# A change to a kernel

A Trainium2 kernel in Tile. Each change is traced through the code before it is run; then its result is given, and at the end why.

## The inputs

From the reference program:

~~~python
D_MODEL = 1024
BATCH = 1
SEQ = 512
DEPTH = 2
RG_WIDTH = D_MODEL // 2
RG_BLOCKS = 8
RG_BLOCK = RG_WIDTH // RG_BLOCKS
CONV_WIDTH = 4
RG_C = 8.0
GLA_HEADS = 4
GLA_VDIM = D_MODEL // 2
GLA_KDIM = GLA_VDIM // 2
GLA_HK = GLA_KDIM // GLA_HEADS
GLA_HV = GLA_VDIM // GLA_HEADS
GLA_LOWRANK = 16
GLA_GATE_TAU = 16.0
GLA_CHUNK = 64
EVEN_IN = 2 * RG_WIDTH + 2 * GLA_KDIM + 2 * GLA_VDIM + GLA_LOWRANK
MIX_WIDTH = RG_WIDTH + GLA_VDIM
FOX_HEADS = 16
FOX_HD = D_MODEL // FOX_HEADS
FOX_BLOCK = 128
ODD_IN = 4 * D_MODEL + FOX_HEADS
D_FF = 4 * D_MODEL
N_EVEN = (DEPTH + 1) // 2
N_ODD = DEPTH // 2
ALPHA = (2 * DEPTH) ** 0.25
BETA = (8 * DEPTH) ** -0.25
LN_EPS = 1e-5
RMS_EPS = 1e-6
kernel_name = "hybrid_rglru_gla_fox_deepnorm_adaln"
~~~

The reference program's inputs, by name, type and shape:

~~~text
x: float32 [1, 512, 1024]
c: float32 [1, 1024]
ada_w: float32 [2, 2, 1024, 3072]
ada_b: float32 [2, 2, 3072]
ln_g: float32 [2, 2, 1024]
ln_b: float32 [2, 2, 1024]
ev_w_in: float32 [1, 1024, 2576]
ev_conv_w: float32 [1, 4, 512]
ev_conv_b: float32 [1, 512]
ev_rg_wa: float32 [1, 8, 64, 64]
ev_rg_ba: float32 [1, 512]
ev_rg_wx: float32 [1, 8, 64, 64]
ev_rg_bx: float32 [1, 512]
ev_rg_lam: float32 [1, 512]
ev_gla_w_up: float32 [1, 16, 256]
ev_gla_b_up: float32 [1, 256]
ev_gla_norm_g: float32 [1, 512]
ev_w_out: float32 [1, 1024, 1024]
od_w_in: float32 [1, 1024, 4112]
od_b_f: float32 [1, 16]
od_q_norm_g: float32 [1, 64]
od_k_norm_g: float32 [1, 64]
od_w_out: float32 [1, 1024, 1024]
mlp_w1: float32 [2, 1024, 4096]
mlp_b1: float32 [2, 4096]
mlp_w2: float32 [2, 4096, 1024]
mlp_b2: float32 [2, 1024]
~~~

## The kernel

This version passes the check below. Parts that the changes do not touch are left out, as marked.

~~~python
import math
from contextlib import ExitStack
import concourse.bass as bass
import concourse.tile as tile
from concourse import mybir
from concourse.masks import make_identity
F32 = mybir.dt.float32
F32R = mybir.dt.float32r
BF16 = mybir.dt.bfloat16
I32 = mybir.dt.int32
AF = mybir.ActivationFunctionType
ALU = mybir.AluOpType
AX = mybir.AxisListType
PSUM = bass.MemoryType.PSUM
DRAM = bass.MemoryType.DRAM
P = 128
D = 1024
S = 512
NT = S // P
KC = D // P
DFF = 4096
ALPHA = (2 * 2) ** 0.25
LN_EPS = 1e-5
RMS_EPS = 1e-6
RSQRT_MAGIC = float(0x5F3759DF)
GK = 0.7978845608028654
GC = 0.044715
NEG = -3.0e38
W_BUFS = 4
WS_BUFS = 2
S2_BUFS = 42
PRED = mybir.dt.uint32
class InOrder:
    def __init__(self, tc, engine, dma=False):
        self._tc, self._engine, self._last, self._dma, self.on = tc, engine, None, dma, False
    def __getattr__(self, name):
        f = getattr(self._engine, name)
        def call(*a, **k):
            x = f(*a, **k)
            if (name == "dma_start") == self._dma:
                if self.on and self._last is not None:
                    self._tc.add_manual_dep(x.ins, self._last.ins.name, mybir.DependencyInfo(
                        mybir.DependencyClass.NoSync, mybir.DependencyReason.DATA), reason="program order")
                self._last = x
            return x
        return call
class Engines:
    def __init__(self, tc):
        nc = tc.nc
        self.sync = InOrder(tc, nc.sync, True)
        self.tensor, self.vector, self.scalar, self.gpsimd = [
            InOrder(tc, e) for e in (nc.tensor, nc.vector, nc.scalar, nc.gpsimd)]
    def order(self, which):
        for c, e in zip("tvsgy", (self.tensor, self.vector, self.scalar, self.gpsimd, self.sync)):
            e.on = c in which
class Trunk:
    def __init__(self, ctx, tc, ins, out):
# ... lines 58 to 60 left out
        pool = lambda name, bufs, **k: ctx.enter_context(tc.tile_pool(name=name, bufs=bufs, **k))
# ... lines 62 to 71 left out
    def ps(self, name="ps"):
        return self.psum.tile([P, 512], F32, tag="ps", name=name)
    def s2(self, name, dtype=F32):
        return self.sp.tile([P, S], dtype, tag="s2", name=name)
    def u8(self, name, dtype=F32R, shape=(4, S)):
        return self.up.tile([P, *shape], dtype, tag="u8", name=name)
    def setup(self):
        nc, i, c = self.nc, self.i, self.const
        self.ident = c.tile([P, P], F32, name="ident")
        make_identity(self.tc.nc, self.ident)
        self.ones = c.tile([P, P], F32, name="ones")
        nc.vector.memset(self.ones, 1.0)
        self.ones_r = c.tile([P, P], F32R, name="ones_r")
        nc.vector.tensor_copy(self.ones_r, self.ones)
        crow = c.tile([KC, P], F32, name="crow")
# ... lines 87 to 91 left out
        craw = c.tile([P, KC], F32, name="craw")
        nc.vector.tensor_copy(craw, pc[:, :KC])
        th = c.tile([P, KC], F32, name="cth")
        nc.scalar.activation(th, craw, AF.Tanh, scale=0.5)
        nc.vector.tensor_scalar(th, th, 0.5, 0.5, op0=ALU.mult, op1=ALU.add)
        self.cs = c.tile([P, KC], F32, name="cs")
        nc.vector.tensor_tensor(self.cs, th, craw, op=ALU.mult)
        self.shift, self.scale1 = {}, {}
        for n in range(4):
            self.shift[n] = c.tile([P, KC], F32, name=f"shift{n}")
            self.scale1[n] = c.tile([P, KC], F32, name=f"scale{n}")
        self.mod_d = {n: self.dram.tile([1, 2 * D], F32, name=f"modd{n}") for n in range(1, 4)}
        self.gate_d = {n: self.dram.tile([1, D], F32, name=f"gated{n}") for n in range(4)}
    def ada_bias(self):
        nc, i, c = self.nc, self.i, self.const
        raw = self.braw
        pt = self.ps()
        nc.tensor.transpose(pt[:, :96], raw[:96], self.ident[:96, :96])
        self.colB = c.tile([P, 96], F32, name="colB")
        nc.vector.tensor_copy(self.colB, pt[:, :96])
    def param_loads(self):
        nc, i = self.nc, self.i
        v = lambda a, s: a.rearrange(s, p=P)
        self.rawR, self.rawA = self.s2("rawR")[:, :P], self.s2("rawA")[:, :P]
        nc.gpsimd.memset(self.rawR, 0.0)
        r, L = 0, []
        load = lambda dst, src: L.append(lambda: nc.sync.dma_start(dst, src))
        for k, src in (
            (16, v(i["ev_conv_w"], "e j (c p) -> (e j c) p")),
# ... lines 121 to 137 left out
    def params(self):
        nc, c = self.nc, self.const
        pt = self.ps()
        nc.tensor.transpose(pt[:, :P], self.rawR, self.ident)
        nc.tensor.transpose(pt[:, P:2 * P], self.rawA, self.ident)
        self.colR = c.tile([P, 41], F32, name="colR")
        nc.vector.tensor_copy(self.colR, pt[:, :41])
        self.colA = c.tile([P, P], F32, name="colA")
        nc.vector.tensor_copy(self.colA, pt[:, P:2 * P])
        self.qg8 = c.tile([P, 1], F32, name="qg8")
        nc.vector.tensor_scalar(self.qg8, self.colR[:, 38:39], 0.125, None, op0=ALU.mult)
        self.hng = c.tile([P, 4], F32, name="hng")
        nc.vector.tensor_scalar(self.hng, self.colR[:, 34:38], 0.5, None, op0=ALU.mult)
        self.hba = c.tile([P, 4], F32, name="hba")
        nc.vector.tensor_scalar(self.hba, self.colR[:, 24:28], 0.5, None, op0=ALU.mult)
    def rg_decay(self):
        nc, c = self.nc, self.const
        lam = self.colR[:, 28:32]
        ab, e, s, s2, acc = [c.tile([P, 4], F32, name=f"lam{k}") for k in range(5)]
# ... lines 157 to 170 left out
        self.c8 = c.tile([P, 8], F32, name="c8")
# ... lines 172 to 176 left out
        tiles = {}
        def load(p):
            if p < len(pieces):
                n, cb, r2 = pieces[p]
                w = self.i["ada_w"][n // 2, n % 2]
                tiles[p] = []
                for q in range(2):
                    st = self.s2(f"ast{n}_{cb}_{r2}_{q}")
                    r = 2 * r2 + q
                    nc.sync.dma_start(st, w[r * P:r * P + P, cb * 512:cb * 512 + 512])
                    tiles[p].append(st)
        def halves(acc):
            hi, lo = self.s2("acch", F32R), self.s2("accl", F32R)
            nc.scalar.copy(hi, acc)
            nc.vector.tensor_tensor(lo, acc, hi.bitcast(F32), op=ALU.subtract)
            return hi, lo
# ... lines 193 to 238 left out
    def tick(self, k=1):
        for _ in range(k):
            for a in self.ada:
                next(a, None)
    def step(self, k=1):
        for _ in range(k):
            if self.later:
                self.later.pop(0)()
    def bc(self, src, name):
        t = []
        for h in range(2):
            x = self.s2(f"{name}_{h}")
            self.nc.sync.dma_start(x, src[:, h * 512:h * 512 + 512].broadcast_to([P, 512]))
            t.append(x)
        return t
    def plan_weights(self):
        i = self.i
        L = []
# ... lines 257 to 259 left out
        def out(w, n):
            for h in range(2):
                for b in range(2):
                    L.append(("half", w, h, b, n))
        def mlp(l):
            w1, w2 = i["mlp_w1"][l], i["mlp_w2"][l]
            up = lambda b: [("ch", w1, b * 512, 256), ("ch", w1, b * 512 + 256, 256)]
            dn = lambda b: [("rows", w2, b * 512, 2 * l + 1), ("rows", w2, b * 512 + 256, 2 * l + 1)]
            L.extend(up(0))
            for b in range(1, 8):
                L.extend(up(b) + dn(b - 1))
            L.extend(dn(7))
        self.wsmall = set()
        def alternate(n0):
            for q in range(n0, len(L)):
                if (q - n0) // 2 % 2:
                    self.wsmall.add(q)
# ... lines 277 to 280 left out
        win = i["od_w_in"][0]
        tok = lambda m, j: ("tok", win, m * D + j * 256)
        L += [tok(0, 0), tok(1, 0), tok(2, 0)]
        for j in range(1, 4):
# ... lines 285 to 292 left out
    def w_dma(self):
# ... lines 294 to 303 left out
        st = self.wp.tile([P, *shape], F32, tag="ws", bufs=WS_BUFS, name="ws")
# ... lines 305 to 307 left out
    def split(self, src, cols, small, eng=None):
# ... lines 309 to 312 left out
        for q in range(n):
# ... lines 314 to 319 left out
            else:
                hi, lo = [self.wp.tile([P, *shape], F32R, tag=x, name=x) for x in ("wh", "wl")]
# ... lines 322 to 326 left out
    def w_pre(self, eng=None):
        nc = self.nc
        if self.n_split >= len(self.wlist):
            return
        while self.n_dma < min(self.n_split + WS_BUFS, len(self.wlist)):
            self.w_dma()
        d = self.wlist[self.n_split]
        st = self.wstage.pop(self.n_split)
        kind = d[0]
        small = self.n_split in self.wsmall
        if kind == "ch":
            r = [self.split(st[:, :, m * P:m * P + P], P, small, eng) for m in range(d[3] // P)]
        elif kind == "tok":
            r = [x for h in range(2) for x in self.split(st[:, 4 * h:4 * h + 4, :], 256, small, eng)]
        elif kind == "half":
            g = self.gates[d[4]][d[2]]
            r = []
            for a in range(2):
                for k in range(2 * a, 2 * a + 2):
                    e = nc.vector if d[4] == 2 and k >= 0 else nc.gpsimd
                    e.tensor_tensor(st[:, k, :], st[:, k, :], g, op=ALU.mult)
                r += self.split(st[:, 2 * a:2 * a + 2, :], 512, small, eng)
        else:
            g = self.gates[d[3]]
            r = []
            for k in range(2):
                for h in range(2):
                    s = st[:, k, h * 512:h * 512 + 512]
                    nc.gpsimd.tensor_tensor(s, s, g[h], op=ALU.mult)
                r.append(self.split(st[:, k:k + 1], 512, small, eng))
        self.wready[self.n_split] = r
        self.n_split += 1
    def w_take(self):
        while self.n_split <= self.n_take:
            self.w_pre()
        r = self.wready.pop(self.n_take)
        self.n_take += 1
        return r
    def mm3(self, ps, terms, first=True, last=True):
        nc = self.nc
        n = len(terms)
        for k, (lh, ll, rh, rl) in enumerate(terms):
            nc.tensor.matmul(ps, lh, rh, start=(first and k == 0), stop=False)
            nc.tensor.matmul(ps, lh, rl, start=False, stop=False)
            nc.tensor.matmul(ps, ll, rh, start=False, stop=(last and k == n - 1))
    def uk(self, k, t0=0, t1=S):
        return (self.uh[k // 4][:, k % 4, t0:t1], self.ul[k // 4][:, k % 4, t0:t1])
    def proj_ch(self, ps, w, t0=0, t1=S):
        self.mm3(ps, [w[k] + self.uk(k, t0, t1) for k in range(KC)])
    def proj_late(self, ps, w, t0, t1):
        nc = self.nc
        for k in range(KC):
            u = self.uk(k, t0, t1)[0]
            nc.tensor.matmul(ps, w[k][0], u, start=(k == 0), stop=False)
            nc.tensor.matmul(ps, w[k][1], u, start=False, stop=False)
        for k in range(KC):
            nc.tensor.matmul(ps, w[k][0], self.uk(k, t0, t1)[1], start=False, stop=(k == KC - 1))
    def proj_tok(self, ps, w, t):
        self.mm3(ps, [self.uk(k, t * P, t * P + P) + w[k] for k in range(KC)])
    def new_u(self):
        self.uh = [self.u8(f"uh{k}") for k in range(2)]
        self.ul = [self.u8(f"ul{k}") for k in range(2)]
    def rsqrt(self, v, n):
        nc = self.nc
        sh = self.tiny.tile([P, n], I32, tag=f"rs_s{n}", name="rs_s")
        nc.vector.tensor_scalar(sh, v.bitcast(I32), 1, None, op0=ALU.logical_shift_right)
        yi = self.tiny.tile([P, n], I32, tag=f"rs_i{n}", name="rs_i")
        nc.vector.tensor_scalar(yi, sh, -1.0, RSQRT_MAGIC - 2.0 ** 31, op0=ALU.mult, op1=ALU.add)
        hv = self.tiny.tile([P, n], F32, tag=f"rs_h{n}", name="rs_h")
        nc.vector.tensor_scalar(hv, v, 0.5, None, op0=ALU.mult)
        y = self.tiny.tile([P, n], F32, tag=f"rs_y{n}", name="rs_y")
        t = self.tiny.tile([P, n], F32, tag=f"rs_t{n}", name="rs_t")
        cur = yi.bitcast(F32)
        for _ in range(3):
# ... lines 401 to 408 left out
    def stats(self, z):
        nc = self.nc
        st = self.tiny.tile([P, 2, 6], F32, tag="st", name="st")
        for h in range(2):
            nc.vector.bn_stats(st[:, h], z[h])
        mv = self.tiny.tile([P, 2], F32, tag="mv", name="mv")
        nc.vector.bn_aggr(mv, st)
        ve = self.tiny.tile([P, 1], F32, tag="ve", name="ve")
        nc.vector.tensor_scalar(ve, mv[:, 1:2], LN_EPS, None, op0=ALU.add)
        return mv[:, 0:1], self.rsqrt(ve, 1)
    def normalize(self, z):
        nc = self.nc
        mu, r = self.stats(z)
        nc.vector.tensor_scalar(z[0], z[0], mu, r, op0=ALU.subtract, op1=ALU.mult)
        nc.vector.tensor_scalar(z[1], z[1], mu, r, op0=ALU.subtract, op1=ALU.mult)
# ... lines 424 to 427 left out
            pt = self.ps("pt")
# ... lines 429 to 442 left out
    def mod_load(self, n):
        self.mod_rows = self.s2(f"modr{n}")[:16, :P]
        self.nc.sync.dma_start(self.mod_rows, self.mod_d[n].rearrange("o (r p) -> (o r) p", p=P))
    def fold(self, n):
        nc = self.nc
        pt = self.ps("pmod")
# ... lines 449 to 452 left out
        G = self.tiny.tile([P, KC], F32, tag="G", bufs=2, name="G")
        B = self.tiny.tile([P, KC], F32, tag="B", bufs=2, name="B")
# ... lines 455 to 460 left out
    def residual_rows(self, n, b2=None, gate=None):
        nc, i = self.nc, self.i
        l, s = (n - 1) // 2, (n - 1) % 2
        A = self.bc(i["ln_g"][l, s:s + 1, :], f"rA{n}")
        B = self.bc(i["ln_b"][l, s:s + 1, :], f"rB{n}")
# ... lines 466 to 468 left out
        if b2 is not None:
            T = self.bc(b2, f"rT{n}")
# ... lines 471 to 474 left out
    def residuals(self, n, X, b2=None, gate=None):
        nc = self.nc
        rows = []
        def some(t, h):
            if not rows:
                rows.extend(self.residual_rows(n, b2, gate))
            nc.gpsimd.tensor_tensor(X[t][h], X[t][h], rows[0][h], op=ALU.mult)
            nc.gpsimd.tensor_tensor(X[t][h], X[t][h], rows[1][h], op=ALU.add)
        self.later += [lambda t=t, h=h: some(t, h) for t in range(NT) for h in range(2)]
    def load_x(self, src):
        X = [[self.s2(f"X{t}_{h}") for h in range(2)] for t in range(NT)]
        for h in range(2):
            for t in range(NT):
                self.nc.sync.dma_start(X[t][h], src[t * P:t * P + P, h * 512:h * 512 + 512])
        return X
    def start(self):
# ... lines 491 to 498 left out
        def load(kc):
# ... lines 500 to 505 left out
            if kc % 2 == 0:
                wst = self.wp.tile([P, 2, 640], F32, tag="ws", bufs=WS_BUFS, name="ws")
# ... lines 508 to 524 left out
        def modulate(kc):
            xs = st[kc][1]
            pt = self.ps("pt")
# ... lines 528 to 531 left out
            for z in range(2):
                nc.tensor.matmul(pc[:, 2 * z:2 * z + 2], ma[:, 0, z], self.ones[:, 0:2], start=True, stop=True)
            nc.vector.tensor_tensor(self.shift[0][:, kc:kc + 1], pc[:, 0:1], self.colB[:, kc:kc + 1], op=ALU.add)
            nc.vector.tensor_scalar(self.scale1[0][:, kc:kc + 1], pc[:, 2:3], self.colB[:, 8 + kc:9 + kc], 1.0,
# ... lines 536 to 544 left out
        def split(kc):
            wst = st[kc][2]
            hi = self.wp.tile([P, 640], F32R, tag="wh", name="wh")
            nc.scalar.copy(hi, wst[:, kc % 2])
            lo = self.wp.tile([P, 640], F32R, tag="wl", name="wl")
            nc.gpsimd.tensor_tensor(lo, wst[:, kc % 2], hi.bitcast(F32), op=ALU.subtract)
            hl[kc] = (hi, lo)
# ... lines 552 to 569 left out
        wz = self.const.tile([P, KC, 16], F32, name="wz")
# ... lines 571 to 577 left out
        wzs = self.const.tile([P, KC, 32], F32R, name="wzs")
        nc.vector.tensor_copy(wzs[:, :, 0:16], wz)
        nc.vector.tensor_tensor(wzs[:, :, 16:32], wz, wzs[:, :, 0:16].bitcast(F32), op=ALU.subtract)
        for kc in range(KC):
            if kc + 3 < KC:
                load(kc + 3)
            if kc == 0:
                loads = self.param_loads()
            for f in loads[3 * kc:3 * kc + 3]:
                f()
            if kc == KC - 2:
                self.w_dma()
            gemm(kc, 0)
            if kc + 1 < KC:
                modulate(kc + 1)
            if kc + 2 < KC:
                sums(kc + 2)
            gemm(kc, 1)
        nc.order("tsv")
        self.w_pre()
        nc.order("")
        self.params()
        self.rg_decay()
        return acc_ps, pz
    def even(self):
        nc, tc, i, s2 = self.nc, self.tc, self.i, self.s2
        acc_ps, pz = self.start()
        self.ada = [self.ada_steps([(0, 4)] + [(1, b) for b in (0, 1, 4)], "g", False),
                    self.ada_steps([(0, 5)] + [(1, b) for b in (2, 3, 5)], "v", False)]
        wup = s2("wup")[:32, 0:256]
        for h in range(2):
            nc.sync.dma_start(wup[16 * h:16 * h + 16, :], i["ev_gla_w_up"][0])
        EA, EB, VV, SS = [self.u8(x, F32) for x in ("EA", "EB", "VV", "SS")]
        WG = [EB[:, 2 + m].rearrange("p (q f) -> p q f", q=4) for m in range(2)]
        for m, nm in enumerate(("ev_rg_wa", "ev_rg_wx")):
            src = i[nm][0].rearrange("(q two) a b -> two a q b", two=2)
            nc.gpsimd.memset(WG[m], 0.0)
            for h in range(2):
                nc.sync.dma_start(WG[m][h * 64:h * 64 + 64, :, h * 64:h * 64 + 64], src[h])
        rmask = s2("rmask")
        nc.gpsimd.memset(rmask, 1.0)
        nc.gpsimd.memset(rmask.rearrange("p (n t) -> p n t", t=64)[:, :, 0:1], 0.0)
        cm = self.const.tile([P, P], PRED, name="cm")
        cf = s2("cf")[:, 0:P]
        nc.gpsimd.memset(cf, 1.0)
        nc.gpsimd.affine_select(out=cf, in_=cf, pattern=[[1, P]], compare_op=ALU.is_ge,
                                fill=0.0, base=0, channel_multiplier=-1)
        nc.gpsimd.memset(cf[0:64, 64:128], 0.0)
        cmb = cm.rearrange("p (o t) -> p o t", o=1).broadcast_to([P, 2, P])
        zs = s2("zs")
        nc.scalar.copy(zs[:32], pz[:32])
        E1, E2, E3, dec = [], [], [], []
        def decays():
            py = self.ps("py"), self.ps("py")
            y, ay = [s2("y"), s2("y")], [s2("ay"), s2("ay")]
            for m in range(2):
                nc.tensor.matmul(py[m], wup[:, m * P:m * P + P], zs[:32], start=True, stop=True)
            nc.order("s")
            for m in range(2):
                nc.scalar.activation(y[m], py[m], AF.Identity, bias=self.colR[:, 32 + m:33 + m])
                nc.scalar.activation(ay[m], py[m], AF.Abs, bias=self.colR[:, 32 + m:33 + m])
            for m in range(2):
                nc.scalar.activation(ay[m], ay[m], AF.Exp, scale=-1.0)
            for m in range(2):
                nc.scalar.activation(ay[m], ay[m], AF.Ln, bias=1.0)
            nc.order("")
            for m in range(2):
                sf = s2("s")
                s = sf.rearrange("p (n t) -> p n t", t=64)
                nc.vector.scalar_tensor_tensor(y[m], y[m], 0.0, ay[m], op0=ALU.min, op1=ALU.subtract)
                nc.vector.tensor_tensor_scan(sf, rmask, y[m], 0.0, op0=ALU.mult, op1=ALU.add)
                e1, e2, e3f = EA[:, m], EA[:, 2 + m], EB[:, m]
                e3 = e3f.rearrange("p (n t) -> p n t", t=64)
                nc.gpsimd.tensor_tensor(e3, s[:, :, 63:64].broadcast_to([P, 8, 64]), s, op=ALU.subtract)
                nc.scalar.activation(e1, sf, AF.Exp, scale=1.0 / 16.0)
                nc.scalar.activation(e2, sf, AF.Exp, scale=-1.0 / 16.0)
                dd = self.const.tile([P, 8], F32, name=f"dec{m}")
                nc.scalar.activation(dd, s[:, :, 63], AF.Exp, scale=1.0 / 16.0)
                nc.scalar.activation(e3f, e3f, AF.Exp, scale=1.0 / 16.0)
                E1.append(e1)
                E2.append(e2)
                E3.append(e3f)
                dec.append(dd)
        XC, RA, RB, RX = [], [], [], []
        def conv(ch):
            xc, pt = s2("xc"), acc_ps[ch]
            cw = lambda j: self.colR[:, 4 * j + ch:4 * j + ch + 1]
            nc.scalar.activation(xc, pt, AF.Identity, scale=cw(3), bias=self.colR[:, 16 + ch:17 + ch])
            for j in range(3):
                d = 3 - j
                nc.vector.scalar_tensor_tensor(xc[:, d:], pt[:, 0:S - d], cw(j), xc[:, d:],
                                               op0=ALU.mult, op1=ALU.add)
            XC.append(xc)
        def rg_gates(ch):
            xc = XC[ch]
            pa, px = self.ps("pa"), self.ps("px")
            nc.tensor.matmul(pa, WG[0][:, ch, :], xc, start=True, stop=True)
            nc.tensor.matmul(px, WG[1][:, ch, :], xc, start=True, stop=True)
            r, ti, T, a2 = s2("rr"), s2("ti"), s2("T"), s2("a2")
            RA.append(s2("RA"))
            RB.append(s2("RB"))
            RX.append(xc)
            ab = s2("ab")
            nc.scalar.activation(ab, pa, AF.Abs, bias=self.colR[:, 20 + ch:21 + ch])
            nc.vector.tensor_scalar(r, pa, self.colR[:, 20 + ch:21 + ch], 0.0, op0=ALU.add, op1=ALU.min)
            nc.scalar.activation(ab, ab, AF.Tanh, scale=0.5)
            nc.scalar.activation(r, r, AF.Exp)
            nc.scalar.activation(ti, px, AF.Tanh, scale=0.5, bias=self.hba[:, ch:ch + 1])
            nc.vector.scalar_tensor_tensor(r, ab, 1.0, r, op0=ALU.add, op1=ALU.mult)
            nc.vector.scalar_tensor_tensor(RX[ch], ti, 1.0, xc, op0=ALU.add, op1=ALU.mult)
            nc.scalar.activation(RA[ch], r, AF.Exp, scale=self.c8[:, ch:ch + 1])
            nc.scalar.activation(T, r, AF.Tanh, scale=self.c8[:, 4 + ch:5 + ch])
            nc.gpsimd.tensor_tensor(a2, RA[ch], RA[ch], op=ALU.mult)
            nc.vector.scalar_tensor_tensor(RB[ch], a2, 1.0, T, op0=ALU.add, op1=ALU.mult)
        gel = []
        def gelu(pt):
            y2, g = s2("y2"), s2("gel")
            nc.scalar.activation(y2, pt, AF.Square)
            nc.gpsimd.tensor_scalar(y2, y2, GC, 1.0, op0=ALU.mult, op1=ALU.add)
            nc.vector.tensor_tensor(y2, y2, pt, op=ALU.mult)
            nc.scalar.activation(y2, y2, AF.Tanh, scale=GK)
            nc.vector.scalar_tensor_tensor(g, y2, 1.0, pt, op0=ALU.add, op1=ALU.mult)
            gel.append(g)
        qd, kd, ke = [], [], []
        w = self.w_take()
        pq = [self.ps("pq") for _ in range(2)]
        self.proj_ch(pq[0], w[0])
        decays()
        conv(0)
        nc.vector.tensor_copy(cm, cf)
        self.w_pre()
        self.proj_ch(pq[1], w[1])
        conv(1)
        self.tick()
        for m in range(2):
            qd.append(s2(f"qd{m}"))
            nc.vector.scalar_tensor_tensor(qd[m], pq[m], 0.125, E1[m], op0=ALU.mult, op1=ALU.mult)
        w = self.w_take()
        for m in range(2):
            pt = self.ps("pk")
            self.proj_ch(pt, w[m])
            if m == 0:
                self.w_pre()
            conv(2 + m)
            kd.append(s2(f"kd{m}"))
            ke.append(s2(f"ke{m}"))
            nc.vector.tensor_tensor(kd[m], pt, E2[m], op=ALU.mult)
            nc.vector.tensor_tensor(ke[m], pt, E3[m], op=ALU.mult)
            self.tick()
        gelu(acc_ps[4])
        V = [VV[:, t] for t in range(NT)]
        KE, kts = [], []
        def ke_t(t):
            pt = self.ps("pke")
            for m in range(2):
                nc.tensor.transpose(pt[:, m * P:m * P + P], ke[m][:, t * P:t * P + P], self.ident)
            if t % 2 == 0:
                kts.append(s2(f"ket{t}"))
            kt = kts[-1][:, (t % 2) * 256:(t % 2) * 256 + 256]
            nc.scalar.copy(kt, pt[:, 0:256])
            KE.append(kt)
        AT, on = {}, {}
        AT2 = [s2(f"at{t}") for t in range(NT)]
        for t in range(NT):
            nc.gpsimd.memset(AT2[t], 0.0)
        def scores(t):
            at2 = AT2[t]
            for par in range(2):
                d0 = par * 64
                pa = self.ps("pat")
                for m in range(2):
                    nc.tensor.matmul(pa[:, m * P:m * P + P], kd[m][d0:d0 + 64, t * P:t * P + P],
                                     qd[m][d0:d0 + 64, t * P:t * P + P], start=True, stop=True)
                at = at2[:, par * 256:par * 256 + 256].rearrange("p (m t) -> p m t", m=2)
                nc.vector.copy_predicated(at, cmb, pa[:, 0:256].rearrange("p (m t) -> p m t", m=2))
                AT[t, par] = at
        for w2 in range(2):
            w = self.w_take()
            for t in range(NT):
                pt = self.ps("pv")
                self.proj_tok(pt[:, 0:256], w, t)
                if t == 0:
                    self.w_pre()
                nc.scalar.copy(V[t][:, w2 * 256:w2 * 256 + 256], pt[:, 0:256])
                if t == 1:
                    rg_gates(w2)
                self.tick()
                if w2 == 0:
                    ke_t(t)
                else:
                    scores(t)
        sg = []
        def silu(w):
            pt = self.ps("pg")
            self.proj_ch(pt, w)
            tg, g = s2("tg"), s2("sg")
            nc.scalar.activation(tg, pt, AF.Tanh, scale=0.5)
            nc.vector.scalar_tensor_tensor(g, tg, 1.0, pt, op0=ALU.add, op1=ALU.mult)
            sg.append(g)
        ST = [SS[:, n // 2, (n % 2) * 256:(n % 2) * 256 + 256].rearrange("p (m v) -> p m v", m=2) for n in range(8)]
        nc.gpsimd.memset(ST[0], 0.0)
        def state(n):
            t, r0 = n // 2, (n % 2) * 64
            pt = self.ps("pkv")
            for h in range(4):
                m, d0 = h // 2, (h % 2) * 64
                nc.tensor.matmul(pt[d0:d0 + 64, m * P:m * P + P], KE[t][r0:r0 + 64, h * 64:h * 64 + 64],
                                 V[t][r0:r0 + 64, h * P:h * P + P], start=True, stop=True)
            for m in range(2):
                nc.vector.scalar_tensor_tensor(ST[n + 1][:, m], ST[n][:, m], dec[m][:, n:n + 1],
                                               pt[:, m * P:m * P + P], op0=ALU.mult, op1=ALU.add)
        def outs(t):
            on[t] = s2("ot")
            pos = []
            for par in range(2):
                d0, at = par * 64, AT.pop((t, par))
                po = self.ps("po")
                for m in range(2):
                    h = 2 * m + par
                    nc.tensor.matmul(po[:, m * P:m * P + P], at[:, m, :], V[t][:, h * P:h * P + P],
                                     start=True, stop=False)
                    for hf in range(2):
                        n = 2 * t + hf
                        nc.tensor.matmul(po[hf * 64:hf * 64 + 64, m * P:m * P + P],
                                         qd[m][d0:d0 + 64, n * 64:n * 64 + 64], ST[n][d0:d0 + 64, m, :],
                                         start=False, stop=True)
                pos.append(po)
            sq = s2("sq")
            for par in range(2):
                half = slice(par * 256, par * 256 + 256)
                nc.scalar.copy(on[t][:, half], pos[par][:, 0:256])
                nc.scalar.activation(sq[:, half], pos[par][:, 0:256], AF.Square)
            nc.vector.tensor_reduce(ss[:, 4 * (t % 2):4 * (t % 2) + 4], sq.rearrange("p (h v) -> p h v", h=4),
                                    op=ALU.add, axis=AX.X)
        def norms(t0):
            nc.vector.tensor_scalar(ss, ss, 1.0 / 128.0, RMS_EPS, op0=ALU.mult, op1=ALU.add)
            r = self.rsqrt(ss, 8)
            for q in range(2):
                x = on[t0 + q].rearrange("p (h v) -> p h v", h=4)
                rb = r[:, 4 * q:4 * q + 4].rearrange("p (h o) -> p h o", o=1).broadcast_to([P, 4, P])
                nc.vector.tensor_tensor(x, x, rb, op=ALU.mult)
        mixh = [self.u8(f"mh{k}") for k in range(2)]
        mixl = [self.u8(f"ml{k}") for k in range(2)]
        def put(k, f):
            nc.scalar.copy(mixh[k // 4][:, k % 4], f)
            nc.vector.tensor_tensor(mixl[k // 4][:, k % 4], f, mixh[k // 4][:, k % 4].bitcast(F32), op=ALU.subtract)
        def rg_put(ch):
            f = s2("rgo")
            nc.vector.scalar_tensor_tensor(f, RB[ch], 0.5, gel[ch], op0=ALU.mult, op1=ALU.mult)
            put(ch, f)
        w = self.w_take()
        silu(w[0])
        rg_gates(2)
        self.tick()
        for n in range(4):
            state(n)
        self.w_pre()
        silu(w[1])
        rg_gates(3)
        self.tick()
        for n in range(4, 7):
            state(n)
        w = self.w_take()
        silu(w[0])
        self.w_pre()
        nc.order("s")
        for ch in range(4):
            nc.scalar.activation(RB[ch], RB[ch], AF.Sqrt, scale=0.25)
        nc.order("")
        for ch in range(4):
            nc.gpsimd.tensor_tensor(RX[ch], RX[ch], RB[ch], op=ALU.mult)
        ss = self.tiny.tile([P, 8], F32, tag="ss8", name="ss")
        outs(0)
        outs(1)
        norms(0)
        self.tick()
        silu(w[1])
        for ch in range(4):
            nc.vector.tensor_tensor_scan(RB[ch], RA[ch], RX[ch], 0.0, op0=ALU.mult, op1=ALU.add)
        self.w_pre()
        self.tick()
        wy = self.w_take() + self.w_take()
        def yr(ch):
            pt = self.ps("pyr")
            self.proj_ch(pt, wy[ch - 1])
            gelu(pt)
            rg_put(ch)
        rg_put(0)
        ss = self.tiny.tile([P, 8], F32, tag="ss8", name="ss")
        outs(2)
        outs(3)
        norms(2)
        yr(1)
        self.tick()
        self.gates[0] = self.bc(self.gate_d[0], "gate0")
        self.w_pre()
        yr(2)
        self.tick()
        for h in range(4):
            pt = self.ps("pot")
            for t in range(NT):
                b = ((h % 2) * 2 + h // 2) * P
                nc.tensor.transpose(pt[:, t * P:t * P + P], on[t][:, b:b + P], self.ident)
            f = s2("glo")
            nc.vector.scalar_tensor_tensor(f, pt, self.hng[:, h:h + 1], sg[h], op0=ALU.mult, op1=ALU.mult)
            put(4 + h, f)
        self.w_pre()
        yr(3)
        self.tick()
        return mixh, mixl
    def mix_out(self, l, X, mixh, mixl, order):
        nc, tc, i = self.nc, self.tc, self.i
        n = 2 * l
        for h in range(2):
            ws = self.w_take() + self.w_take()
            for t in range(NT):
                tok = slice(t * P, t * P + P)
                pt = self.ps("pw")
                terms = [(mixh[k // 4][:, k % 4, tok], mixl[k // 4][:, k % 4, tok]) + ws[k] for k in order]
                self.mm3(pt, terms[:2], True, False)
                if h == 1 and t >= 2:
                    self.to_u(X[t - 2], t - 2, G, Bc)
                self.mm3(pt, terms[2:], False, True)
                self.tick(2)
                if h == 0 and t == 1:
                    self.tick(99)
                    self.gates[n + 1] = self.bc(self.gate_d[n + 1], f"gate{n + 1}")
                    self.mod_load(n + 1)
                if l == 0:
                    nc.vector.scalar_tensor_tensor(X[t][h], X[t][h], ALPHA, pt, op0=ALU.mult, op1=ALU.add)
                else:
                    nc.vector.tensor_tensor(X[t][h], X[t][h], pt, op=ALU.add)
                if h == 1:
                    if t == 0:
                        G, Bc = self.fold(n + 1)
                        self.new_u()
                    self.normalize(X[t])
                if t % 2 == 0:
                    self.w_pre(nc.gpsimd if h else None)
        def rest(t):
            self.to_u(X[t], t, G, Bc)
            if t == 3:
                self.residuals(n + 1, X, i["mlp_b2"][l:l + 1, :], self.gates[n + 1])
        return X, rest
    def mlp(self, l, X, rest, last):
        nc, i = self.nc, self.i
        n = 2 * l + 1
        nb = 8
        def up(b):
            hh, hl = self.u8("hh"), self.u8("hl")
            ws = self.w_take() + self.w_take()
            pts = [self.ps("p1") for _ in range(4)]
            if b == 0:
                part = lambda f, t0, t1: self.proj_late(pts[f][:, t0 * P:t1 * P], ws[f], t0 * P, t1 * P)
                part(0, 0, 2)
                rest(2)
                part(1, 0, 2)
                part(2, 0, 2)
                rest(3)
                part(3, 0, 2)
            for f in range(4):
                if b == 0:
                    part(f, 2, 4)
                else:
                    self.proj_ch(pts[f], ws[f])
                if f % 2 == 0:
                    self.w_pre()
                col = 64 + l * 32 + b * 4 + f
                r, h2 = self.s2("r"), self.s2("h2")
                nc.scalar.activation(r, pts[f], AF.Relu, bias=self.colA[:, col:col + 1])
                nc.scalar.activation(hh[:, f], r, AF.Square)
                nc.vector.tensor_tensor(h2, r, r, op=ALU.mult)
                nc.vector.tensor_tensor(hl[:, f], h2, hh[:, f].bitcast(F32), op=ALU.subtract)
                if b:
                    self.step(2)
                    if f % 2:
                        self.tick()
            return hh, hl
        def down(b, hh, hl, mid=None, after=None, byhalf=False):
            ws = self.w_take() + self.w_take()
            for t in range(NT):
                tok = slice(t * P, t * P + P)
                pts = [self.ps("p2") for _ in range(2)]
                def product(k, h, c=slice(0, 512)):
                    self.mm3(out(h, c), [(hh[:, k, tok], hl[:, k, tok]) + tuple(w[:, c] for w in ws[k][h])],
                             k == 0, k == 3)
                end = last and byhalf and t == NT - 1
                if end:
                    pts.append(self.ps("p2"))
                out = lambda h, c: pts[2 if c.start else h][:, c]
                halves = (slice(0, 256), slice(256, 512))
                if end:
                    order = [(k, 0) for k in range(4)] + [(k, 1, c) for c in halves for k in range(4)]
                elif byhalf:
                    order = [(k, h) for h in range(2) for k in range(4)]
                else:
                    order = [(k, h) for k in range(4) for h in range(2)]
                for q, kh in enumerate(order):
                    if q == 2 and mid is not None:
                        mid(t)
                    product(*kh)
                    if byhalf and q == 3:
                        nc.vector.tensor_tensor(X[t][0], X[t][0], pts[0], op=ALU.add)
                if t % 2 == 0:
                    self.w_pre()
                for h in range(1 if byhalf else 0, 2):
                    for c in halves if end else (slice(0, 512),):
                        nc.vector.tensor_tensor(X[t][h][:, c], X[t][h][:, c], out(h, c), op=ALU.add)
                if after is not None:
                    after(t)
                if t % 2:
                    self.tick()
        prev = up(0)
        for b in range(1, nb):
            cur = up(b)
            down(b - 1, *prev)
            prev = cur
        self.tick(99)
        if last:
            g = self.bc(i["ln_g"][1, 1:2, :], "fg")
            bb = self.bc(i["ln_b"][1, 1:2, :], "fb")
            eps = self.const.tile([P, 1], F32, name="eps")
            nc.gpsimd.memset(eps, LN_EPS)
            def after(t):
                end = t == NT - 1
                cols = [(h, c) for h in range(2) for c in (0, 256)] if end else [(0, None), (1, None)]
                part = lambda x, h, c: x[h] if c is None else x[h][:, c:c + 256]
                st = self.tiny.tile([P, len(cols), 6], F32, tag=f"st{len(cols)}", name="st")
                for q, (h, c) in enumerate(cols):
                    nc.vector.bn_stats(st[:, q], part(X[t], h, c))
                mv = self.tiny.tile([P, 2], F32, tag="mv", name="mv")
                nc.vector.bn_aggr(mv, st)
                mu = mv[:, 0:1]
                sd = self.tiny.tile([P, 3], F32, tag="sd", name="sd")
                r = sd[:, 1:2]
                nc.scalar.activation(sd[:, 0:1], mv[:, 1:2], AF.Sqrt, bias=eps)
                onv = (0, 1) if end else (1,) if t == NT - 2 else ()
                for h in onv:
                    nc.vector.scalar_tensor_tensor(X[t][h], X[t][h], mu, g[h], op0=ALU.subtract, op1=ALU.mult)
                nc.vector.reciprocal(r, sd[:, 0:1])
                if not end:
                    nc.vector.tensor_scalar(sd[:, 2:3], mu, r, -1.0, op0=ALU.mult, op1=ALU.mult)
                for h, c in [(0, None)] + cols[2:] if end else cols:
                    x = part(X[t], h, c)
                    if h in onv:
                        nc.vector.scalar_tensor_tensor(x, x, r, part(bb, h, c), op0=ALU.mult, op1=ALU.add)
                    else:
                        nc.scalar.activation(x, x, AF.Identity, scale=r, bias=sd[:, 2:3])
                        nc.gpsimd.tensor_tensor(x, x, g[h], op=ALU.mult)
                        nc.gpsimd.tensor_tensor(x, x, bb[h], op=ALU.add)
                    c0 = h * 512 + (c or 0)
                    nc.sync.dma_start(self.out[0, t * P:t * P + P, c0:c0 + x.shape[1]], x)
            down(nb - 1, *prev, after=after, byhalf=True)
            return
        self.mod_load(n + 1)
        G, Bc = self.fold(n + 1)
        def mid(t):
            if t >= 2:
                self.to_u(X[t - 2], t - 2, G, Bc)
        def after(t):
            if t == 0:
                self.new_u()
            self.normalize(X[t])
            for h in range(2):
                nc.sync.dma_start(self.xd[t * P:t * P + P, h * 512:h * 512 + 512], X[t][h])
        down(nb - 1, *prev, mid=mid, after=after, byhalf=True)
        return lambda t: self.to_u(X[t], t, G, Bc)
    def fox(self, rest):
        nc, tc, i, s2 = self.nc, self.tc, self.i, self.s2
        win = i["od_w_in"][0]
        OG, QK, ST, VS, DM, PR, PT, GT = [], {}, {}, {}, {}, {}, {}, {}
        og = lambda kc: OG[kc // 4][:, kc % 4]
        heads = lambda ap: ap.rearrange("p (a d) -> p a d", d=64)
        def v_units(j):
            w = self.w_take()
            VS[j] = self.u8(f"vs{j}")
            split = VS[j].rearrange("p t (a two d) -> p t a two d", a=4, two=2)
            def unit(t):
                pt = self.ps("pfv")
                self.proj_tok(pt[:, 0:256], w, t)
                if t == 0:
                    self.w_pre()
                hi, lo = split[:, t, :, 0, :], split[:, t, :, 1, :]
                nc.scalar.copy(hi, heads(pt[:, 0:256]))
                nc.vector.tensor_tensor(lo, heads(pt[:, 0:256]), hi.bitcast(F32), op=ALU.subtract)
            return unit
        def qk_units(j, m):
            w = self.w_take()
            pts = {}
            QK[j, m] = [s2("qt") for _ in range(2)]
            ssq = self.tiny.tile([P, 16], F32, tag="ssq", name="ssq")
            def unit(t):
                b = t // 2
                if t % 2 == 0:
                    pts[b] = self.ps("pqk")
                pt, qt = pts[b], QK[j, m][b]
                self.proj_tok(pt[:, (t % 2) * 256:(t % 2) * 256 + 256], w, t)
                if t == 0:
# ... lines 1076 to 1091 left out
        def stack(j, pr, m):
            pt = self.ps("pqt")
            for t in range(NT):
                c0 = (t % 2) * 256 + pr * P
                nc.tensor.transpose(pt[:, t * P:t * P + P], QK[j, m][t // 2][:, c0:c0 + P], self.ident)
            h0 = 4 * j + 2 * pr
            if m == 1:
                kl = s2("kl", F32R)
            for hd in range(2):
# ... lines 1101 to 1108 left out
                else:
                    nc.scalar.activation(x[b:b + 64], src, AF.Copy, scale=g)
                    nc.vector.scalar_tensor_tensor(kl[a:a + 64], src, g, x[a:a + 64].bitcast(F32),
                                                   op0=ALU.mult, op1=ALU.subtract)
                ST[h0 + hd, m] = x
            if m == 1:
                ST[h0, 2] = ST[h0 + 1, 2] = kl
        def forget_weights():
            wf = s2("wf")[:, 0:P].rearrange("p (k f) -> p k f", k=KC)
            nc.sync.dma_start(wf, win[:, 4 * D:4 * D + 16].rearrange("(k p) f -> p k f", p=P))
            ws = s2("wfs", F32R)[:, 0:384].rearrange("p (k f) -> p k f", k=KC)
            nc.gpsimd.memset(ws.bitcast(F32), 0.0)
            nc.vector.tensor_copy(ws[:, :, 0:16], wf)
            nc.vector.tensor_tensor(ws[:, :, 32:48], wf, ws[:, :, 0:16].bitcast(F32), op=ALU.subtract)
            return ws
        def forget():
# ... lines 1125 to 1139 left out
            self.fd = self.dram.tile([16, S], F32, name="fd")
            nc.sync.dma_start(self.fd, F)
            self.Fc = self.const.tile([P, NT, 16], F32, name="Fc")
            def cols():
                pt = self.ps("pft")
                for t in range(NT):
                    nc.tensor.transpose(pt[:, t * 16:t * 16 + 16], F[:, t * P:t * P + P], self.ident[:16, :16])
                nc.vector.tensor_copy(self.Fc.rearrange("p t h -> p (t h)"), pt[:, 0:64])
            return cols
        SEG = [(0, 0), (1, 0), (0, 128), (2, 0)]
        def seg(tiles, t, c0=0, c1=None):
            k, o = SEG[t]
            return tiles[k][:, o + c0:o + (c1 if c1 is not None else (t + 1) * P)]
        def att_decay(h):
            nf = s2("nf")
            nc.sync.dma_start(nf, self.fd[h:h + 1, :].broadcast_to([P, S]))
            dm = [s2("Dm") for _ in range(3)]
            for t in (1, 0, 2, 3):
                nc.gpsimd.tensor_scalar(seg(dm, t), nf[:, 0:(t + 1) * P], -1.0, self.Fc[:, t, h:h + 1],
                                        op0=ALU.mult, op1=ALU.add)
                dg = seg(dm, t, t * P)
                nc.gpsimd.affine_select(out=dg, in_=dg, pattern=[[-1, P]], compare_op=ALU.is_ge,
                                        fill=NEG, base=0, channel_multiplier=1)
            DM[h] = dm
        def att_scores(h):
            q, kh, kl = ST.pop((h, 0)), ST.pop((h, 1)), ST.pop((h, 2))
            a = (h % 2) * 64
            dm = DM.pop(h)
            mx = self.tiny.tile([P, 3, 4], F32, tag="mx", name="mx")
            sm, pts = [s2("Sm") for _ in range(3)], [self.ps("psc") for _ in range(3)]
            for t in (1, 0, 2, 3):
                n, c = (t + 1) * P, slice(t * P, t * P + P)
                nc.tensor.matmul(seg(pts, t), q[:, c], kh[:, 0:n], start=True, stop=False)
                nc.tensor.matmul(seg(pts, t), q[a:a + 64, c], kl[a:a + 64, 0:n], start=False, stop=True)
            for t in (1, 0, 2, 3):
                nc.vector.tensor_tensor_reduce(seg(sm, t), seg(pts, t), seg(dm, t), 1.0, NEG,
                                               ALU.add, ALU.max, mx[:, 0, t:t + 1])
            nc.vector.tensor_scalar(mx[:, 1], mx[:, 0], -1.0, None, op0=ALU.mult)
# ... lines 1178 to 1181 left out
        def att_norm(h):
            sm, mx = PR[h]
            rc = self.tiny.tile([P, 4], F32, tag="rc", name="rc")
            nc.vector.reciprocal(rc, mx[:, 2])
            for t in (0, 1, 2, 3):
                nc.gpsimd.tensor_scalar(seg(sm, t), seg(sm, t), rc[:, t:t + 1], 1.0, op0=ALU.mult, op1=ALU.mult)
# ... lines 1188 to 1254 left out
        def stream():
            for j in range(1, 4):
                for make in (lambda: qk_units(j, 0), lambda: qk_units(j, 1), lambda: v_units(j)):
                    u = make()
                    for t in range(NT):
                        yield lambda: u(t)
            for j in range(4):
                u = g_units(j)
                for m in range(2):
                    for half in range(2):
                        yield lambda: u(m, half)
        units = stream()
        def run(k=1):
            for _ in range(k):
                f = next(units, None)
                if f:
                    f()
        mix = {}
        def gated(kc):
            x = og(kc)
            nc.vector.scalar_tensor_tensor(x, GT.pop(kc), 1.0, x, op0=ALU.add, op1=ALU.mult)
# ... lines 1276 to 1286 left out
        steps = {
            "a": lambda h: att_scores(h + 1) if h < 15 else None,
            "d": lambda h: att_decay(h + 2) if h < 14 else None,
            "n": lambda h: att_norm(h + 1) if h < 15 else None,
            "t": att_transpose,
            "v": att_values,
            "u": lambda h: run(),
            "0": lambda h: stack(h // 4 + 1, 0, 0) if h < 12 else None,
            "1": lambda h: stack(h // 4 + 1, 0, 1) if h < 12 else None,
            "2": lambda h: stack(h // 4 + 1, 1, 0) if h < 12 else None,
            "3": lambda h: stack(h // 4, 1, 1),
        }
        orders = ("aduntu3uv", "datunuuv", "adnu0ut1uv", "audntu2uv")
        for h in range(16):
# ... lines 1301 to 1303 left out
            if j == 3:
                if e == 0:
                    self.gates[2] = self.bc(self.gate_d[2], "gate2")
                if e == 1:
                    X = self.load_x(self.xd)
# ... lines 1309 to 1324 left out
    def run(self):
        self.xd = self.dram.tile([S, D], F32, name="xd")
        mix = self.even()
        X, rest = self.mix_out(0, self.load_x(self.i["x"][0]), *mix, (0, 1, 2, 4, 5, 6, 7, 3))
        self.ada = [self.ada_steps([(n, b) for n in (2, 3) for b in range(0, 6, 2)], "g", True),
                    self.ada_steps([(n, b) for n in (2, 3) for b in range(1, 6, 2)], "v", True)]
        rest = self.mlp(0, X, rest, False)
        X, *mix = self.fox(rest)
        X, rest = self.mix_out(1, X, *mix, range(KC))
        self.mlp(1, X, rest, True)
_INS = ["x", "c", "ada_w", "ada_b", "ln_g", "ln_b", "ev_w_in", "ev_conv_w", "ev_conv_b", "ev_rg_wa", "ev_rg_ba",
        "ev_rg_wx", "ev_rg_bx", "ev_rg_lam", "ev_gla_w_up", "ev_gla_b_up", "ev_gla_norm_g", "ev_w_out", "od_w_in",
        "od_b_f", "od_q_norm_g", "od_k_norm_g", "od_w_out", "mlp_w1", "mlp_b1", "mlp_w2", "mlp_b2"]
_OUTS = [((1, 512, 1024), "float32")]
def kernel(**inputs):
# ... lines 1340 to 1344 left out
    for name in _INS:
        a = _np.ascontiguousarray(inputs[name])
        arrays[f"in_{name}_dram"] = a
        args[name] = nc.dram_tensor(f"in_{name}_dram", a.shape, mybir.dt.from_np(a.dtype), kind="ExternalInput").ap()
    outs = []
    for k, (shape, dtype) in enumerate(_OUTS):
        outs.append(nc.dram_tensor(f"out_{k}_dram", shape, mybir.dt.from_np(_np.dtype(dtype)),
                                   kind="ExternalOutput").ap())
    with tile.TileContext(nc, schedule_with_timeline_sim=True) as tc:
        with ExitStack() as ctx:
            Trunk(ctx, tc, args, outs[0]).run()
# ... lines 1356 to 1358 left out
~~~

## The check

Each version is built for the chip and then run in the instruction-level simulator with its race detector on. The run must end, and the outputs must be finite and agree with the reference within bounds. A version can fail by a data race, a semaphore race, a deadlock, NaN or inf, wrong values, a read of memory that it has not written, or a refusal by the build. The simulator fills memory that was never written with NaN and refuses most reads of bytes that still belong to an earlier tile. Tile gives a tile its slot at its first write; tiles of one tag take their slots in the order in which the code first writes them, while other ready work may be reordered; a deadlock over slots is found when the kernel is built. The race detector takes semaphore waits and drains, with what follows from them, as order. Queue order serves between TensorE's matmuls and transposes, except in the row-tile case below; on another engine it does not order a compute instruction's write after an earlier compute instruction's read, whatever the distance. It also counts as data races, when nothing orders them, two engines on one PSUM bank and 32-partition quadrant, reads included; two matmuls from different row tiles of one tiling mode into one bank and quadrant; and two Pool instructions in which different Q7 cores both read or both write the same 16 partitions, the cores being counted from each operand's start partition. A wait on an engine's compute instruction covers its earlier compute instructions. Most reads of SBUF or PSUM bytes last written under another tensor's name are refused, padding included.

## Change 1, to the kernel above

~~~diff
--- before.py
+++ after.py
@@ -776,16 +776,21 @@
             sg.append(g)
         ST = [SS[:, n // 2, (n % 2) * 256:(n % 2) * 256 + 256].rearrange("p (m v) -> p m v", m=2) for n in range(8)]
         nc.gpsimd.memset(ST[0], 0.0)
-        def state(n):
-            t, r0 = n // 2, (n % 2) * 64
-            pt = self.ps("pkv")
-            for h in range(4):
-                m, d0 = h // 2, (h % 2) * 64
-                nc.tensor.matmul(pt[d0:d0 + 64, m * P:m * P + P], KE[t][r0:r0 + 64, h * 64:h * 64 + 64],
-                                 V[t][r0:r0 + 64, h * P:h * P + P], start=True, stop=True)
-            for m in range(2):
-                nc.vector.scalar_tensor_tensor(ST[n + 1][:, m], ST[n][:, m], dec[m][:, n:n + 1],
-                                               pt[:, m * P:m * P + P], op0=ALU.mult, op1=ALU.add)
+        def states(t0):
+            chunks = [n for n in range(2 * t0, 2 * t0 + 4) if n < 7]
+            pts = [self.ps("pkv") for _ in range(2)]
+            at = lambda n, m: pts[n % 2][:, (n // 2 - t0) * 256 + m * P:(n // 2 - t0) * 256 + m * P + P]
+            for par in range(2):
+                for n in chunks[par::2]:
+                    r0 = par * 64
+                    for h in range(4):
+                        m, d0 = h // 2, (h % 2) * 64
+                        nc.tensor.matmul(at(n, m)[d0:d0 + 64], KE[n // 2][r0:r0 + 64, h * 64:h * 64 + 64],
+                                         V[n // 2][r0:r0 + 64, h * P:h * P + P], start=True, stop=True)
+            for n in chunks:
+                for m in range(2):
+                    nc.vector.scalar_tensor_tensor(ST[n + 1][:, m], ST[n][:, m], dec[m][:, n:n + 1], at(n, m),
+                                                   op0=ALU.mult, op1=ALU.add)
         def outs(t):
             on[t] = s2("ot")
             pos = []
@@ -829,14 +834,12 @@
         silu(w[0])
         rg_gates(2)
         self.tick()
-        for n in range(4):
-            state(n)
+        states(0)
         self.w_pre()
         silu(w[1])
         rg_gates(3)
         self.tick()
-        for n in range(4, 7):
-            state(n)
+        states(2)
         w = self.w_take()
         silu(w[0])
         self.w_pre()
~~~

### Trace

1. The diff, hunk by hunk.
- Hunk 1 replaces `state(n)` (one "ps" tile per chunk) with `states(t0)`. It has two "ps" tiles per call, a column map `at(n, m)`, matmuls grouped by chunk parity, then all VectorE updates of `ST[n + 1]`.
- Hunk 2, first part: `for n in range(4): state(n)` becomes `states(0)`.
- Hunk 2, second part: `for n in range(4, 7): state(n)` becomes `states(2)`.
No pool, shape, tag or engine is altered. `SS`, `KE`, `V` and `dec` keep their contents.

2. Chunk lists. For `t0 = 0`, `range(0, 4)` gives 0, 1, 2, 3. For `t0 = 2`, `range(4, 8)` with `n < 7` gives 4, 5, 6. That is the set 0 to 6, each once, as before. `chunks` starts at an even number in both calls. Parity 0 therefore takes 0, 2 and then 4, 6, and parity 1 takes 1, 3 and then 5. The old row start `(n % 2) * 64` equals `par * 64` for each.

3. Columns of `at(n, m)`, which start at `(n // 2 - t0) * 256 + m * P`.
- n=0: tile 0, columns 0:128 and 128:256.
- n=1: tile 1, the same columns.
- n=2: tile 0, 256:384 and 384:512.
- n=3: tile 1, 256:384 and 384:512.
- n=4: 4//2-2 = 0, tile 0, 0:256.
- n=5: tile 1, 0:256.
- n=6: 6//2-2 = 1, tile 0, 256:512.
No two chunks of a call share columns of one tile. The largest end is 512, the width of the [128, 512] fp32 tile, 2048 bytes and one bank. `at(n, m)[d0:d0 + 64]` slices partitions of a [128, 128] view, giving 64 by 128.

4. Are all bytes that VectorE reads written? Each chunk has h=0 (m=0, d0=0), h=1 (m=0, d0=64), h=2 (m=1, d0=0) and h=3 (m=1, d0=64). Both halves of the partitions are covered for both m. In `states(2)`, tile 1 columns 256:512 are never written, because chunk 7 is filtered out. The read loop runs over the same `chunks`, so those columns are never read either.

5. Do different row tiles meet in one bank? Operands with `r0 = 0` occupy partitions 0 to 63 and those with `r0 = 64` occupy 64 to 127, two row tiles of one mode. The PSUM page of the Trainium skill says that two TensorE writes from different row tiles into one bank and quadrant collide. Packing chunks 0 and 1 into one bank would meet that. Here the tile is `pts[n % 2]`, so even chunks (`r0 = 0`) write only tile 0 and odd chunks (`r0 = 64`) only tile 1. Two live tiles are two banks. Within tile 0, chunks 0 and 2 come from the same row tile, and h=0 against h=1 differ only in column tile and so in quadrants. The index `n % 2` closes this.

6. Does a later `start=True` damage an earlier product? Chunk 2's first matmul into tile 0 clears the bits of the bank over quadrants 0 and 1, chunk 0's columns included. The clear touches bits, not data, and each product is a complete group, `start=True, stop=True`. No later matmul adds to chunk 0's columns. The data stay for VectorE. Inside one old chunk, h=2 already cleared over h=0's finished columns in the same way, so the pattern is legal in itself: nothing accumulates across a clear.

7. Can VectorE read a bank while TensorE writes it? The update for chunk 0 reads tile 0, columns 0:128, while chunk 2's matmuls write 256:512 of the same bank. In code order all matmuls of a call stand before all updates. Tile serializes any same-bank pair of two engines within a tensor, disjoint columns included. The read of chunk 0 therefore waits for chunk 2's matmuls as well. No TensorE write to either tile follows a VectorE read of it within the call. Closed by the bank-level dependency, with the code order making the wait one-way.

8. Slots of tag "ps". The first write of `pts[0]` is chunk 0, h=0, and that of `pts[1]` is chunk 1, h=0, in the order of the `tile()` calls. Does taking `pts[1]` before `pts[0]` is read create a cycle? `pts[0]`'s readers wait only for matmuls of chunks 0 and 2, and in the printed loop both stand before chunk 1's. `pts[1]` waits for the release of some earlier tile. The nearest earlier ones in the printed lines are `pg` of `silu(w[0])` and `pa`, `px` of `rg_gates(2)`; their readers are ScalarE and VectorE operations traced before the call and needing no output of `states`. The bufs count of the pool is in an omitted line, and so is what `ada_steps` holds across a `tick`. Two tiles live at once is no more than `rg_gates` (`pa`, `px`) or one par pair in `outs` asks for in the same function, and `mlp` asks for four with `p1`. There is no `tick` inside `states`. No cycle is visible.

9. Slot reuse between row tiles. A bank released by `states(0)` may be taken by `states(2)` with the other parity. The release depends on all accessors, VectorE reads included, and those follow every matmul of the tile. The new first matmul waits for it, so the two row tiles do not overlap there.

10. The recurrence. `for n in chunks: for m in range(2)` writes `ST[n + 1][:, m]` from `ST[n][:, m]`, `dec[m][:, n:n + 1]` and `at(n, m)`. Trip n=0 reads `ST[0]`, zeroed by the GpSimd memset, and writes `ST[1]`. Trip n=3 writes `ST[4]`. `states(2)` trip n=4 reads `ST[4]`, and trip n=6 writes `ST[7]`, the last of the eight. Order is ascending, so each link is a read after write that Tile tracks. `dec` has eight columns and index 6 is the highest.

11. Operands of the update: one tensor from SBUF, one from PSUM, a [128, 1] SBUF scalar, output in SBUF, all starting at partition 0. Only one input is from PSUM, which VectorE permits. The matmul operands are 64 partitions by 64 columns and 64 by 128, both fp32 and both starting at `r0`. `KE[n // 2]` and `V[n // 2]` reach index 3 at n=6; all four of each were filled in the `w2` loop before.

12. Consumers. `outs(0)` and `outs(1)` read `ST[0]` to `ST[3]`, `outs(2)` and `outs(3)` read `ST[4]` to `ST[7]`, all traced after both calls. No printed line of `even` still names `state`. The lambda `at` is local to `states`, and `at` in `scores` and `outs` is their own local, so nothing is shadowed. `pts` and `t0` are read by the lambda only inside the same call.

13. Weighing. The values are the same products and the same recurrence. The riskiest new access is the sharing of one bank by two chunks, which would collide if their row tiles differed; `pts[n % 2]` keeps one row tile per bank. The second is the VectorE read beside the other chunk's matmuls, closed by same-bank serialization. The forecast is that the version passes, with a small remainder for the omitted pool size.

Verdict before the run: it passes the check (chance of passing: 95 in 100).

### Result

The version passed the check.

## Why change 1 passed

A near version failed with a data race:

~~~text
PsumBankConflict: PSUM bank conflict (core 0): PE WRITE(pkv_1426) and the earlier PE WRITE(pkv_1426) both use PSUM bank 0, partitions 0-31, and nothing orders them: the earlier instruction is PE instruction #539 and engine PE is only synchronized with PE instructions through #504. PSUM collision: two Tensor Engine matmuls from different row tiles (stationary operands at SBUF partitions 0 and 64, tiling mode 64x64) write the same PSUM bank quadrant (partitions 0-63 and 0-63) without ordering. The PE array runs different row tiles of one tiling mode concurrently; on trn2 this is NRT error 1004 (PSUM_COLLISION) at 4 or more fp32 columns per matmul and silently wrong sums at 1-2 columns.
[cut]
~~~

From that version to this one:

~~~diff
--- before.py
+++ after.py
@@ -777,18 +777,19 @@
         ST = [SS[:, n // 2, (n % 2) * 256:(n % 2) * 256 + 256].rearrange("p (m v) -> p m v", m=2) for n in range(8)]
         nc.gpsimd.memset(ST[0], 0.0)
-        def states(t):
-            pt = self.ps("pkv")
-            chunks = [n for n in (2 * t, 2 * t + 1) if n < 7]
-            for n in chunks:
-                r0, c0 = (n % 2) * 64, (n % 2) * 256
-                for h in range(4):
-                    m, d0 = h // 2, (h % 2) * 64
-                    nc.tensor.matmul(pt[d0:d0 + 64, c0 + m * P:c0 + m * P + P], KE[t][r0:r0 + 64, h * 64:h * 64 + 64],
-                                     V[t][r0:r0 + 64, h * P:h * P + P], start=True, stop=True)
+        def states(t0):
+            chunks = [n for n in range(2 * t0, 2 * t0 + 4) if n < 7]
+            pts = [self.ps("pkv") for _ in range(2)]
+            at = lambda n, m: pts[n % 2][:, (n // 2 - t0) * 256 + m * P:(n // 2 - t0) * 256 + m * P + P]
+            for par in range(2):
+                for n in chunks[par::2]:
+                    r0 = par * 64
+                    for h in range(4):
+                        m, d0 = h // 2, (h % 2) * 64
+                        nc.tensor.matmul(at(n, m)[d0:d0 + 64], KE[n // 2][r0:r0 + 64, h * 64:h * 64 + 64],
+                                         V[n // 2][r0:r0 + 64, h * P:h * P + P], start=True, stop=True)
             for n in chunks:
                 for m in range(2):
-                    c0 = (n % 2) * 256 + m * P
-                    nc.vector.scalar_tensor_tensor(ST[n + 1][:, m], ST[n][:, m], dec[m][:, n:n + 1],
-                                                   pt[:, c0:c0 + P], op0=ALU.mult, op1=ALU.add)
+                    nc.vector.scalar_tensor_tensor(ST[n + 1][:, m], ST[n][:, m], dec[m][:, n:n + 1], at(n, m),
+                                                   op0=ALU.mult, op1=ALU.add)
         def outs(t):
             on[t] = s2("ot")
@@ -835,5 +836,4 @@
         self.tick()
         states(0)
-        states(1)
         self.w_pre()
         silu(w[1])
@@ -841,5 +841,4 @@
         self.tick()
         states(2)
-        states(3)
         w = self.w_take()
         silu(w[0])
~~~

In the near version `states(t)` took one `pt = self.ps("pkv")` and placed chunks `2 * t` and `2 * t + 1` at `c0 = (n % 2) * 256`. Chunk 0 takes its operands from rows 0:64 and chunk 1 from rows 64:128. Both wrote partitions 0 to 127 of one bank. The message names exactly this: two writes of `pkv_1426`, bank 0, stationary operands at partitions 0 and 64, tiling mode 64x64. Separate columns do not help, because the collision is counted by bank and quadrant. Queue order does not help either, since different row tiles run concurrently. The message states that rule, and the PSUM page of the Trainium skill says the same.

In the passing version `pts[n % 2]` sends even chunks (`r0 = 0`) to one tile and odd chunks (`r0 = 64`) to the other. Two live tiles never share a bank. Chunks 0 and 2 now share a tile, but both come from row tile 0, so queue order serves. The original `state(n)` was protected by taking a fresh `self.ps("pkv")` for every chunk.

Each product is a complete `start=True, stop=True` group, so a later clear of bits leaves finished columns intact. VectorE's reads beside the other chunk's columns wait through Tile's same-bank serialization. Columns 256:512 of the odd tile in `states(2)` stay unwritten, and `n < 7` keeps them unread.

The trace in hindsight. The forecast was right. Step 5 decided it: it named the collision of row tiles in one bank, and closed it with the index `n % 2`; the near version's run confirms that hazard. One sentence of step 8 is false: the readers of `pts[0]` do not wait only for the matmuls of chunks 0 and 2. The update for chunk 2 reads `ST[2]`, which the update for chunk 1 writes from `pts[1]`, so `pts[0]` is released only after `pts[1]` has been written and read. The two tiles must therefore hold slots at the same time, and one slot would not be enough. Recounted: chunks 0 to 3 and 4 to 6, largest column end 512, highest `dec` index 6, last state `ST[7]`. Step 8 rested partly on left-out lines, the bufs count of the "ps" pool and what `ada_steps` holds across a `tick`; the pass settles that the build finds no slot deadlock. It also settles for the checker the ordering of VectorE reads in step 7 and of slot reuse in step 9. No run on a chip is shown.

To carry over. When matmul outputs that had a PSUM tile each are packed into shared tiles, check the start partition of the operands of every matmul that lands in one bank and quadrant: disjoint columns and queue order do not protect two different row tiles of one tiling mode.
